# A change to a kernel

A Trainium2 kernel in Tile. Each change is traced through the code before it is run; then its result is given, and at the end why.

## The inputs

From the reference program:

~~~python
D_MODEL = 2048
BATCH = 1
SEQ = 256
DEPTH = 1
N_MIXERS = 3
N_HEADS = 16
HEAD_DIM = D_MODEL // N_HEADS
D_FF = 4 * D_MODEL
CONV_WIDTH = 31
MOBA_BLOCK = 256
MOBA_TOPK = 3
MOBA_Q_CHUNK = 16
FOX_Q_BLOCK = 128
NORM_EPS = 1e-6
NEG_INF = -1e30
LAYER_MIXERS = tuple(i % N_MIXERS for i in range(DEPTH))
N_CONV = LAYER_MIXERS.count(0)
N_MOBA = LAYER_MIXERS.count(1)
N_FOX = LAYER_MIXERS.count(2)
kernel_name = 'hybrid_conv_moba_fox_decoder'
_drawn_inputs = setup_inputs
def setup_inputs(seed: int = 0) -> dict:
    key = jax.random.key(seed)
    ks = iter(jax.random.split(key, 32))
    d = D_MODEL
    sd = d ** -0.5
    return {
        'x': _normal(next(ks), (BATCH, SEQ, d), 1.0),
        'c': _normal(next(ks), (BATCH, d), 1.0),
        'norm1_g': 1.0 + _normal(next(ks), (DEPTH, d), 0.02),
        'norm2_g': 1.0 + _normal(next(ks), (DEPTH, d), 0.02),
        'mod_w': _normal(next(ks), (DEPTH, d, 6 * d), 0.5 * sd),
        'mod_b': _normal(next(ks), (DEPTH, 6 * d), 0.02),
        'mlp_w1': _normal(next(ks), (DEPTH, d, D_FF), sd),
        'mlp_w2': _normal(next(ks), (DEPTH, D_FF, d), D_FF ** -0.5),
        'conv_w_in': _normal(next(ks), (N_CONV, d, 2 * d), sd),
        'conv_b_in': _normal(next(ks), (N_CONV, 2 * d), 0.02),
        'conv_dw_w': _normal(next(ks), (N_CONV, CONV_WIDTH, d), CONV_WIDTH ** -0.5),
        'conv_dw_b': _normal(next(ks), (N_CONV, d), 0.02),
        'conv_ln_g': 1.0 + _normal(next(ks), (N_CONV, d), 0.02),
        'conv_ln_b': _normal(next(ks), (N_CONV, d), 0.02),
        'conv_w_out': _normal(next(ks), (N_CONV, d, d), sd),
        'conv_b_out': _normal(next(ks), (N_CONV, d), 0.02),
        'moba_w_qkv': _normal(next(ks), (N_MOBA, d, 3 * d), sd),
        'moba_q_g': 1.0 + _normal(next(ks), (N_MOBA, HEAD_DIM), 0.02),
        'moba_k_g': 1.0 + _normal(next(ks), (N_MOBA, HEAD_DIM), 0.02),
        'moba_w_o': _normal(next(ks), (N_MOBA, d, d), sd),
        'fox_w_in': _normal(next(ks), (N_FOX, d, 4 * d + N_HEADS), sd),
        'fox_b_f': 2.0 + _normal(next(ks), (N_FOX, N_HEADS), 0.5),
        'fox_q_g': 1.0 + _normal(next(ks), (N_FOX, HEAD_DIM), 0.02),
        'fox_k_g': 1.0 + _normal(next(ks), (N_FOX, HEAD_DIM), 0.02),
        'fox_w_o': _normal(next(ks), (N_FOX, d, d), sd),
    }
def setup_inputs(seed=0):
    import zlib
    import numpy as np
    out = dict(_drawn_inputs(seed))
    spreads = {}
    factors = {'norm1_g': 4.607,
     'norm2_g': 3.335,
     'conv_b_in': 4.783,
     'conv_ln_g': 4.246,
     'conv_ln_b': 4.767,
     'conv_b_out': 2.942,
     'conv_dw_b': 7.004}
    for name, (base, spread) in spreads.items():
        noise = np.random.default_rng([zlib.crc32(name.encode()), seed]).standard_normal(out[name].shape)
        drawn = base * np.exp(spread * noise) if base else spread * noise
        out[name] = jnp.asarray(drawn.astype(out[name].dtype))
    for name, factor in factors.items():
        out[name] = (out[name] * factor).astype(out[name].dtype)
    return out
~~~

## The kernel

This version passes the check below. Lines that stand in the diff are not repeated here, as marked.

~~~python
from contextlib import ExitStack
import concourse.bass as bass
import concourse.tile as tile
from concourse import mybir
from concourse._compat import with_exitstack
F32 = mybir.dt.float32
F32R = mybir.dt.float32r
AF = mybir.ActivationFunctionType
ALU = mybir.AluOpType
PSUM = bass.MemoryType.PSUM
P = 128
T = 256
D = 2048
KT = D // P
FF = 4 * D
QUARTERS = FF // D
TAPS = 31
PAD = TAPS - 1
EPS = 1e-6
VEC = {}
_at = 0
# ... lines 22 to 34 stand in the diff
    acts = ctx.enter_context(tc.tile_pool(name="acts", bufs=1))
    tmp = ctx.enter_context(tc.tile_pool(name="tmp", bufs=2))
    ps = ctx.enter_context(tc.tile_pool(name="ps", bufs=2, space=PSUM))
    v = const.tile([P, NVEC], F32, name="v")
    nc.scalar.dma_start(v, vec)
    def col(name, j=0, n=1):
        at = VEC[name] + j
        return v[:, at : at + n]
    xs = []
    for i in range(4):
        t = acts.tile([P, 4, T], F32, name=f"x{i}")
        nc.scalar.dma_start(t, x[:, 4 * i : 4 * i + 4, :])
        xs.append(t)
    def xt(k):
        return xs[k // 4][:, k % 4, :]
    ones = const.tile([P, P], F32, name="ones")
# ... lines 51 to 217 stand in the diff
    def cv(k):
# ... lines 219 to 361 stand in the diff
    import concourse.bacc as bacc
    from concourse.bass_utils import run_bass_kernel_spmd
    def cols(a):
        return np.asarray(a).reshape(-1, P).T
    def blocks(w):
# ... lines 367 to 379 stand in the diff
        "w2": blocks(np.asarray(mlp_w2)[0]),
    }
    nc = bacc.Bacc("TRN2", target_bir_lowering=False, num_devices=1)
    aps = [nc.dram_tensor(n, a.shape, F32, kind="ExternalInput").ap() for n, a in arrays.items()]
    out = nc.dram_tensor("out", (P, KT, T), F32, kind="ExternalOutput").ap()
    with tile.TileContext(nc) as tc:
        conv_block(tc, *aps, out)
    r = run_bass_kernel_spmd(nc, [arrays], core_ids=[0])
    y = r.results[0]["out"]
    return np.ascontiguousarray(y.transpose(1, 0, 2).reshape(D, T).T)[None]
~~~

## The check

Each version is built for the chip and then run in the instruction-level simulator with its race detector on. The run must end, and the outputs must be finite and agree with the reference within bounds. A version can fail by a data race, a semaphore race, a deadlock, NaN or inf, wrong values, a read of memory that it has not written, or a refusal by the build. The simulator fills memory that was never written with NaN and refuses most reads of bytes that still belong to an earlier tile. Tile gives a tile its slot at its first write; tiles of one tag take their slots in the order in which the code first writes them, while other ready work may be reordered; a deadlock over slots is found when the kernel is built.

## Change 1, to the kernel above

~~~diff
--- before.py
+++ after.py
@@ -22,13 +22,31 @@
 for _name, _n in (
     ("c", KT), ("n1g", KT), ("n2g", KT), ("modb", 6 * KT), ("b_in", 2 * KT),
     ("dwb", KT), ("lng", KT), ("lnb", KT), ("b_out", KT), ("dww", KT * TAPS),
+    ("pick", 4), ("ident", P), ("fold", 2 * P),
 ):
     VEC[_name] = _at
     _at += _n
 NVEC = _at
 SH1, SC1, G1, SH2, SC2, G2 = range(6)
+GROUPS = [[4 * SH1 + b, 4 * SC1 + b] for b in range(4)]
+GROUPS += [[4 * w + b for b in range(n)] for w, n in ((G1, 4), (SH2, 4), (SC2, 2), (G2, 1))]
+ROWS = [nb for g in GROUPS for nb in g]
+COLS = [SC2 * KT + k for k in range(8, KT)] + [G2 * KT + k for k in range(4, KT)]
+RAW = 5
+SEQUENCE = [0, 1, 2, 14] + list(range(3, 14)) + [15]
+POOL_TILES = (14,)
+PE_TILES = (15,)
+DVE_GROUPS = [[0], [1, 2], [3, 4], [5, 6], [7, 8], [9, 10], [11, 12], [13]]
+SHIFT = 3
+SHIFTED = 5
+STAT_AT = {8: 0, 12: 1}
+LATE_IN = [1] * 15 + [10]
+TAIL = [4, 3, 3]
+LATE_OUT = [3] * 8
+CONV_RATE = 30
+POOL_RATE = 1
 @with_exitstack
-def conv_block(ctx: ExitStack, tc: tile.TileContext, x, vec, mod_w, w_in, w_out, w1, w2, out):
+def conv_block(ctx: ExitStack, tc: tile.TileContext, x, vec, c_row, mod_r, mod_c, w_in, w_out, w1, w2, out):
     nc = tc.nc
     const = ctx.enter_context(tc.tile_pool(name="const", bufs=1))
     wts = ctx.enter_context(tc.tile_pool(name="wts", bufs=1))
@@ -51,167 +69,223 @@
     nc.gpsimd.memset(ones, 1.0)
     eps = const.tile([P, 1], F32, name="eps")
     nc.gpsimd.memset(eps, EPS)
-    cz = const.tile([P, KT, 32], F32, name="cz")
+    cz = const.tile([P, KT, 35], F32, name="cz")
     nc.gpsimd.memset(cz, 0.0)
-    nc.scalar.activation(cz[:, :, 0], col("c", 0, KT), AF.Silu)
+    nc.scalar.activation(cz[:, :, 3], col("c", 0, KT), AF.Silu)
     modc = const.tile([P, 6 * KT], F32, name="modc")
-    amp = const.tile([P, KT], F32, name="amp")
+    amps = {w: const.tile([P, KT], F32, name=f"amp{w}") for w in (SC1, SC2)}
+    warm = const.tile([P, 1], F32, name="warm")
+    def table(func):
+        nc.scalar.activation(warm, eps, func)
     raw = {}
     parts = {}
-    def load_w(key, src):
-        raw[key] = wts.tile([P, KT, P], F32, name="raw", bufs=5)
-        nc.sync.dma_start(raw[key], src)
+    order = []
+    state = {"loaded": 0, "used": 0}
+    def source(key):
+        kind = key[0]
+        if kind == "mod":
+            return mod_r[ROWS.index(key[1]), key[2]]
+        if kind == "col":
+            return mod_c[COLS.index(key[1])]
+        if kind == "in":
+            return w_in[key[1] + key[2] * KT]
+        if kind == "out":
+            return w_out[2 * key[1] + key[2]]
+        if kind == "up":
+            return w1[key[1] * KT + 2 * key[2] + key[3]]
+        if kind == "down":
+            return w2[2 * key[2] + key[3], key[1]]
+        return c_row
+    def top_up(ahead=RAW):
+        while state["loaded"] < min(state["used"] + ahead, len(order)):
+            key = order[state["loaded"]]
+            raw[key] = wts.tile([P, KT, P], F32, name="raw", bufs=RAW)
+            nc.sync.dma_start(raw[key], source(key))
+            state["loaded"] += 1
+    def take(key):
+        assert order[state["used"]] == key, (order[state["used"]], key)
+        state["used"] += 1
+        top_up(RAW + 1)
+        return raw.pop(key)
+    HALF = KT // 2
     def split_w(key, engine):
-        hi = wts.tile([P, KT, P], F32R, name="hi", bufs=3)
-        lo = wts.tile([P, KT, P], F32R, name="lo", bufs=3)
-        w = raw.pop(key)
-        nc.scalar.activation(hi, w, AF.Copy)
-        engine.tensor_tensor(lo, w, hi.bitcast(F32), op=ALU.subtract)
-        parts[key] = hi, lo
-    hl = {}
-    def new_hl(k):
-        hl[k] = acts.tile([P, 2 * T], F32R, name="hl", bufs=KT)
-        return hl[k]
-    def split_act(dst, src, engine=None):
-        nc.scalar.activation(dst[..., 0:T], src, AF.Copy)
-        (engine or nc.vector).tensor_tensor(
-            dst[..., T : 2 * T], src, dst[..., 0:T].bitcast(F32), op=ALU.subtract
-        )
-    def mm(p, c, key, moving):
-        hi, lo = parts.pop(key)
-        for k in range(KT):
-            nc.tensor.matmul(p[:, c, :], hi[:, k, :], moving(k), start=(k == 0), stop=(k == KT - 1))
+        w = take(key)
+        halves = []
+        for h in range(2):
+            ks = slice(h * HALF, (h + 1) * HALF)
+            hi = wts.tile([P, HALF, P], F32R, name="hi", bufs=6)
+            lo = wts.tile([P, HALF, P], F32R, name="lo", bufs=6)
+            nc.scalar.activation(hi, w[:, ks, :], AF.Copy)
+            engine.tensor_tensor(lo, w[:, ks, :], hi.bitcast(F32), op=ALU.subtract)
+            halves.append((hi, lo))
+        parts[key] = halves
+    def split_act(dst, src):
+        nc.scalar.activation(dst[:, :, 0:T], src, AF.Copy)
+        nc.vector.tensor_tensor(dst[:, :, T : 2 * T], src, dst[:, :, 0:T].bitcast(F32), op=ALU.subtract)
+    def mm(p, c, key, acts_of, ks=range(KT)):
+        halves = parts[key]
+        for k in ks:
+            hi, lo = halves[k // HALF]
+            m = acts_of[k // 2][:, k % 2, :]
+            nc.tensor.matmul(p[:, c, :], hi[:, k % HALF, :], m, start=(k == 0), stop=(k == KT - 1))
             nc.tensor.matmul(
-                p[:, c, T : 2 * T], lo[:, k, :], moving(k)[:, 0:T], start=False, stop=(k == KT - 1),
+                p[:, c, T : 2 * T], lo[:, k % HALF, :], m[:, 0:T], start=False, stop=(k == KT - 1),
                 skip_group_check=True,
             )
-    row_ps = {}
+    row_ps = []
     pending = []
     def mod_chunk(nb, kg):
-        w = raw.pop(("mod", nb, kg))
-        if kg == 0:
-            row_ps[nb] = ps.tile([P, 512], F32, name="row", bufs=1)
+        w = take(("mod", nb, kg))
+        group = next(g for g in GROUPS if nb in g)
+        b = group.index(nb)
+        begin, end = b == 0 and kg == 0, b == len(group) - 1 and kg == 3
+        if begin:
+            row_ps.append(ps.tile([P, 512], F32, name="row", bufs=1))
         for k in range(4):
             nc.tensor.matmul(
-                row_ps[nb][32 * k : 32 * k + 32, :], cz[:, 4 * kg + k, :], w[:, 512 * k // 128 : 512 * (k + 1) // 128, :],
-                start=(kg == 0), stop=(kg == 3),
+                row_ps[0][32 * k : 32 * k + 32, :], cz[:, 4 * kg + k, 3 - b : 35 - b], w[:, 4 * k : 4 * k + 4, :],
+                start=begin, stop=end,
             )
-        if kg == 3:
+        if end:
             r = tmp.tile([P, 512], F32, name="rowsb", bufs=1)
-            nc.scalar.activation(r, row_ps.pop(nb), AF.Copy)
-            pending.append((nb, r))
+            nc.scalar.activation(r, row_ps.pop(), AF.Copy)
+            pending.append((group, r))
+    def mod_bias(at, n, src):
+        cs = slice(at, at + n)
+        nc.vector.tensor_tensor(modc[:, cs], src, col("modb", at, n), op=ALU.add)
+        which, k = divmod(at, KT)
+        if which in amps:
+            g = col("n1g" if which == SC1 else "n2g", k, n)
+            nc.vector.scalar_tensor_tensor(amps[which][:, k : k + n], modc[:, cs], 1.0, g, op0=ALU.add, op1=ALU.mult)
+        elif which in (G1, G2):
+            nc.vector.tensor_scalar(modc[:, cs], modc[:, cs], 1.0, None, op0=ALU.add)
     def mod_finish():
         while pending:
-            nb, r = pending.pop(0)
-            p = ps.tile([P, 512], F32, name="small", bufs=1)
+            group, r = pending.pop(0)
+            n = len(group)
+            p = ps.tile([P, 512], F32, name="row", bufs=1)
             for j in range(4):
-                nc.tensor.matmul(p[:, j : j + 1], r[:, j * P : (j + 1) * P], ones[:, 0:1], start=True, stop=True)
-            cs = slice(4 * nb, 4 * nb + 4)
-            nc.vector.tensor_tensor(modc[:, cs], p[:, 0:4], col("modb", 4 * nb, 4), op=ALU.add)
-            if nb // 4 in (SC1, SC2):
-                g = col("n1g" if nb // 4 == SC1 else "n2g", 4 * (nb % 4), 4)
-                o = amp[:, 4 * (nb % 4) : 4 * (nb % 4) + 4]
-                nc.vector.scalar_tensor_tensor(o, modc[:, cs], 1.0, g, op0=ALU.add, op1=ALU.mult)
-            elif nb // 4 in (G1, G2):
-                nc.vector.tensor_scalar(modc[:, cs], modc[:, cs], 1.0, None, op0=ALU.add)
+                nc.tensor.matmul(
+                    p[:, n * j : n * j + n], r[:, j * P : (j + 1) * P], col("pick", 0, n), start=True, stop=True
+                )
+            for b, nb in enumerate(group):
+                mod_bias(4 * nb, 4, p[:, 0 : 4 * n].rearrange("p (j n) -> p n j", n=n)[:, b, :])
+    def mod_col(at):
+        w = take(("col", at)).rearrange("p k n -> p (k n)")
+        cb = state["cb"]
+        nc.vector.scalar_tensor_tensor(
+            w, w, 1.0, cb, op0=ALU.mult, op1=ALU.mult, accum_out=modc[:, at : at + 1]
+        )
+    def mods(keys):
+        for key in keys:
+            if key[0] == "mod":
+                mod_chunk(*key[1:])
+            elif key[0] == "col":
+                mod_col(key[1])
+            else:
+                state["cb"] = take(key).rearrange("p k n -> p (k n)")
+                nc.scalar.activation(state["cb"], state["cb"], AF.Silu)
     def mcol(which, k):
         return modc[:, which * KT + k : which * KT + k + 1]
-    def column_sum(tiles):
-        p = ps.tile([P, 512], F32, name="small", bufs=1)
+    def column_sum(p, tiles, first=True, last=True):
         for i, s in enumerate(tiles):
-            nc.tensor.matmul(p[:, 0:T], ones, s, start=(i == 0), stop=(i == len(tiles) - 1))
-        return p[:, 0:T]
-    def rsqrt_of(total):
-        sd = tmp.tile([P, T], F32, name="sd", bufs=1)
-        ms = tmp.tile([P, T], F32, name="ms", bufs=1)
+            nc.tensor.matmul(
+                p, ones, s, start=first and i == 0, stop=last and i == len(tiles) - 1
+            )
+    def inverse_root(sd, ms):
         r = tmp.tile([P, T], F32, name="r", bufs=1)
         q = tmp.tile([P, T], F32, name="q", bufs=1)
-        nc.scalar.activation(sd, total, AF.Sqrt, bias=eps, scale=1.0 / D)
-        nc.vector.tensor_scalar(ms, total, 1.0 / D, EPS, op0=ALU.mult, op1=ALU.add)
         nc.vector.reciprocal(r, sd)
         nc.vector.tensor_tensor(q, r, r, op=ALU.mult)
         nc.vector.tensor_tensor(q, q, ms, op=ALU.mult)
         nc.vector.tensor_scalar(q, q, -0.5, 1.5, op0=ALU.mult, op1=ALU.add)
         nc.vector.tensor_tensor(r, r, q, op=ALU.mult)
         return r
-    def sum_of_squares(src):
+    def rms_factor(total):
+        sd = tmp.tile([P, T], F32, name="sd", bufs=1)
+        ms = tmp.tile([P, T], F32, name="ms", bufs=1)
+        nc.scalar.activation(sd, total, AF.Sqrt, bias=eps, scale=1.0 / D)
+        nc.vector.tensor_scalar(ms, total, 1.0 / D, EPS, op0=ALU.mult, op1=ALU.add)
+        return inverse_root(sd, ms)
+    def two():
+        return tmp.tile([P, 2, T], F32, name="two", bufs=6)
+    def pair_of(tiles, k2):
+        return tiles[k2 // 2][:, 2 * (k2 % 2) : 2 * (k2 % 2) + 2, :]
+    def spread(r):
+        return r[:, None, :].to_broadcast([P, 2, T])
+    hl = [None] * HALF
+    def new_hl(k2):
+        hl[k2] = acts.tile([P, 2, 2 * T], F32R, name="hl", bufs=HALF)
+        return hl[k2]
+    def modulate(k2, r, sh, sc):
+        n = two()
+        h = two()
+        nc.vector.tensor_tensor(n, pair_of(xs, k2), spread(r), op=ALU.mult)
+        for c in range(2):
+            k = 2 * k2 + c
+            nc.scalar.activation(h[:, c, :], n[:, c, :], AF.Identity, bias=mcol(sh, k), scale=amps[sc][:, k : k + 1])
+        split_act(new_hl(k2), h)
+    def squares(src):
         s = tmp.tile([P, 4, T], F32, name="sq", bufs=1)
         nc.scalar.activation(s, src, AF.Square)
         return s
-    def modulate(k, r, sh):
-        n = tmp.tile([P, T], F32, name="n", bufs=2)
-        h = tmp.tile([P, T], F32, name="h", bufs=2)
-        nc.vector.tensor_tensor(n, xt(k), r, op=ALU.mult)
-        nc.vector.tensor_scalar(h, n, amp[:, k : k + 1], mcol(sh, k), op0=ALU.mult, op1=ALU.add)
-        split_act(new_hl(k), h)
-    items = []
-    for b in range(4):
-        for nb in (SH1 * 4 + b, SC1 * 4 + b):
-            items += [("mod", nb, kg) for kg in range(4)]
-    late = [("mod", G1 * 4 + b, kg) for b in range(4) for kg in range(4)]
-    late += [("mod", 4 * w + b, kg) for b in range(4) for w in (SH2, SC2) for kg in range(4)]
-    last = [("mod", G2 * 4 + b, kg) for b in range(4) for kg in range(4)]
-    for i in range(KT):
-        items.append(("in", i))
-        n = (i + 1) * 3 // 2 - i * 3 // 2
-        items += late[:n]
-        late = late[n:]
-    for i in range(KT // 2):
-        items.append(("out", i))
-        items += late[:3]
-        late = late[3:]
-    assert not late
+    first = [("mod", 4 * w + b, kg) for b in range(4) for w in (SH1, SC1) for kg in range(4)]
+    late = [("mod", 4 * G1 + b, kg) for b in range(4) for kg in range(4)]
+    late += [("mod", 4 * SH2 + b, kg) for b in range(4) for kg in range(4)]
+    late += [("mod", 4 * SC2 + b, kg) for b in range(2) for kg in range(4)]
+    late += [("c",)] + [("col", SC2 * KT + k) for k in range(8, KT)]
+    last = [("mod", 4 * G2, kg) for kg in range(4)] + [("col", G2 * KT + k) for k in range(4, KT)]
+    jobs = [("in", i) for i in SEQUENCE] + [("out", i) for i in range(HALF)]
     for q in range(QUARTERS):
-        for i in range(KT // 2):
-            items.append(("up", q, i))
-            items += last[:2]
-            last = last[2:]
-        for i in range(KT // 2):
-            items.append(("down", q, i))
-    def chunks(item):
-        if item[0] == "mod":
-            return [(item, mod_w[item[1], item[2]])]
-        if item[0] == "in":
-            i = item[1]
-            return [(item + (0,), w_in[i]), (item + (1,), w_in[KT + i])]
-        if item[0] == "out":
-            return [(item + (c,), w_out[2 * item[1] + c]) for c in range(2)]
-        if item[0] == "up":
-            return [(item + (c,), w1[item[1] * KT + 2 * item[2] + c]) for c in range(2)]
-        return [(item + (c,), w2[2 * item[2] + c, item[1]]) for c in range(2)]
-    loads = [c for it in items for c in chunks(it)]
-    state = {"loaded": 0, "split": 0, "live": 0}
-    splits = [c[0] for it in items if it[0] != "mod" for c in chunks(it)]
-    order = {c[0]: i for i, c in enumerate(loads)}
-    def load_until(n):
-        while state["loaded"] < min(n, len(loads)):
-            load_w(*loads[state["loaded"]])
-            state["loaded"] += 1
-    def engine_for(key):
-        return nc.gpsimd if key[0] in ("in", "out") else nc.vector
-    def split_until(n):
-        while state["split"] < min(n, len(splits)):
-            key = splits[state["split"]]
-            load_until(order[key] + 1)
-            split_w(key, engine_for(key))
-            state["split"] += 1
+        jobs += [("up", q, i) for i in range(HALF)] + [("down", q, i) for i in range(HALF)]
+    quota = {("in", i): n for i, n in zip(SEQUENCE, LATE_IN)}
+    quota.update({("out", i): LATE_OUT[i] for i in range(HALF)})
+    after = {}
+    for job in jobs:
+        n = quota.get(job, 0)
+        after[job], late = late[:n], late[n:]
+        if job[:2] == ("up", 0):
+            after[job], last = last[:2], last[2:]
+    assert not late and not last
+    order += first[:16] + [jobs[0] + (c,) for c in range(2)]
+    order += first[16:24] + [jobs[1] + (0,)]
+    order += first[24:] + [jobs[1] + (1,)]
+    for n, job in enumerate(jobs):
+        if 0 < n < len(jobs) - 1:
+            order += [jobs[n + 1] + (c,) for c in range(2)]
+        order += after[job]
+    def splits(job):
+        for c in range(2):
+            on_pool = job[0] == "in" or (job[0] == "out" and job[1] < 2)
+            split_w(job + (c,), nc.gpsimd if on_pool else nc.vector)
     def evac(p):
-        t1 = tmp.tile([P, 2, T], F32, name="t1", bufs=2)
-        t2 = tmp.tile([P, 2, T], F32, name="t2", bufs=2)
+        t1 = two()
+        t2 = two()
         nc.scalar.activation(t1, p[:, :, T : 2 * T], AF.Copy)
         nc.vector.tensor_tensor(t2, p[:, :, 0:T], t1, op=ALU.add)
         return t2
-    s = sum_of_squares(xs[0])
-    sums = [s]
-    tot = None
+    top_up()
     p = ps.tile([P, 512], F32, name="small", bufs=1)
     for i in range(4):
-        s = sum_of_squares(xs[i])
-        for j in range(4):
-            nc.tensor.matmul(p[:, 0:T], ones, s[:, j, :], start=(i + j == 0), stop=(i + j == 6))
-    r1 = rsqrt_of(p[:, 0:T])
-    pos = 0
-    done = 0
+        s = squares(xs[i])
+        column_sum(p[:, 0:T], [s[:, j, :] for j in range(4)], i == 0, i == 3)
+    r1 = rms_factor(p[:, 0:T])
+    table(AF.Sigmoid)
+    p = ps.tile([P, 2, 2 * T], F32, name="mm", bufs=2)
+    for b in range(4):
+        mods(first[8 * b : 8 * b + 8])
+        mod_finish()
+        if b == 2:
+            split_w(jobs[1] + (0,), nc.vector)
+        modulate(2 * b, r1, SH1, SC1)
+        modulate(2 * b + 1, r1, SH1, SC1)
+        if b == 1:
+            split_w(jobs[0] + (0,), nc.vector)
+            split_w(jobs[0] + (1,), nc.vector)
+        for bb in {1: (0, 1), 2: (2,), 3: (3,)}.get(b, ()):
+            for c in range(2):
+                mm(p, c, jobs[0] + (c,), hl, range(4 * bb, 4 * bb + 4))
+    split_w(jobs[1] + (1,), nc.vector)
     conv_pool = tc.tile_pool(name="conv", bufs=1)
     cp = conv_pool.__enter__()
     cvs = [cp.tile([P, 4, T], F32, name=f"cv{i}") for i in range(4)]
@@ -219,143 +293,239 @@
         return cvs[k // 4][:, k % 4, :]
     u = {}
     conv_ops = []
-    def queue_conv(a):
-        accs = [ps.tile([P, 2, T], F32, name="acc", bufs=2) for _ in range(2)]
-        def tap(ct, j):
-            acc = accs[ct - a][:, j % 2, :]
-            src = u[ct][:, j : j + T]
-            w = col("dww", ct * TAPS + j)
-            if j < 2:
-                nc.vector.tensor_scalar(acc, src, w, None, op0=ALU.mult)
-            else:
-                nc.vector.scalar_tensor_tensor(acc, src, w, acc, op0=ALU.mult, op1=ALU.add)
-        def close(ct):
-            s = tmp.tile([P, T], F32, name="s", bufs=2)
-            nc.scalar.activation(s, accs[ct - a][:, 1, :], AF.Identity, bias=col("dwb", ct))
-            nc.vector.tensor_tensor(cv(ct), accs[ct - a][:, 0, :], s, op=ALU.add)
-        for j in range(0, TAPS):
-            for ct in (a, a + 1):
-                conv_ops.append((tap, ct, j))
-        conv_ops.append((close, a))
-        conv_ops.append((close, a + 1))
-    def run_conv(n):
-        for _ in range(min(n, len(conv_ops))):
-            f, *args = conv_ops.pop(0)
+    pool_ops = []
+    prod_ops = []
+    def tap_of(ct, j):
+        return u[ct][:, j : j + T], col("dww", ct * TAPS + j)
+    def tap(out, acc, ct, j):
+        s, w = tap_of(ct, j)
+        if acc is None and (ct < SHIFTED or j > 1):
+            nc.vector.tensor_scalar(out, s, w, None, op0=ALU.mult)
+        elif acc is None:
+            nc.vector.scalar_tensor_tensor(out, s, w, state["shift"], op0=ALU.mult, op1=ALU.add)
+        else:
+            nc.vector.scalar_tensor_tensor(out, s, w, acc, op0=ALU.mult, op1=ALU.add)
+    def first_tap(out, ct):
+        s, w = tap_of(ct, 0)
+        nc.scalar.activation(out, s, AF.Identity, scale=w, bias=col("dwb", ct))
+    def join(out, acc, s):
+        nc.vector.tensor_tensor(out, acc, s, op=ALU.add)
+    pre = {}
+    def queue_conv(cts):
+        banks = [ps.tile([P, 2, T], F32, name="acc", bufs=2) for _ in range(2)]
+        chains = {ct: [] for ct in cts}
+        for n in range(4):
+            chains[cts[n % len(cts)]].append(banks[n // 2][:, n % 2, :])
+        rest = {ct: tmp.tile([P, T], F32, name="rest", bufs=2) for ct in cts}
+        for j in range(1, TAPS):
+            for ct in cts:
+                c = chains[ct]
+                n = len(c)
+                if j == 2:
+                    before = pre.pop(ct)
+                elif j == 1 or j - 1 >= n:
+                    before = None if j - 1 < n else c[(j - 1) % n]
+                else:
+                    before = None
+                after = rest[ct] if j == TAPS - 1 else c[(j - 1) % n]
+                conv_ops.append((tap, after, before, ct, j))
+        for ct in cts:
+            c = chains[ct]
+            last = (TAPS - 2) % len(c)
+            todo = [a for n, a in enumerate(c) if n != last]
+            for a in todo[:-1]:
+                conv_ops.append((join, rest[ct], a, rest[ct]))
+            conv_ops.append((join, cv(ct), todo[-1], rest[ct]))
+    prods = {}
+    def pool_prods(ct, j):
+        pr = prods[ct, j] = cp.tile([P, 2, T], F32, name="pr", bufs=2)
+        for i in range(min(2, TAPS - j)):
+            s, w = tap_of(ct, j + i)
+            nc.scalar.activation(pr[:, i, :], s, AF.Identity, scale=w)
+    def pool_first(acc, ct):
+        first_tap(acc[:, 0, :], ct)
+        s, w = tap_of(ct, 1)
+        nc.scalar.activation(acc[:, 1, :], s, AF.Identity, scale=w)
+    def pool_add(acc, ct, j):
+        n = min(2, TAPS - j)
+        nc.gpsimd.tensor_tensor(acc[:, 0:n, :], acc[:, 0:n, :], prods.pop((ct, j))[:, 0:n, :], op=ALU.add)
+    def pool_close(acc, ct):
+        nc.gpsimd.tensor_tensor(cv(ct), acc[:, 0, :], acc[:, 1, :], op=ALU.add)
+    def shift(tiles, n):
+        nc.gpsimd.tensor_tensor(tiles, tiles, state["shift"][:, None, :].to_broadcast([P, n, T]), op=ALU.add)
+    def find_shift():
+        p = ps.tile([P, 512], F32, name="small", bufs=1)
+        column_sum(p[:, 0:T], [cv(k) for k in range(SHIFT)])
+        state["shift"] = cp.tile([P, T], F32, name="shift", bufs=1)
+        nc.scalar.activation(state["shift"], p[:, 0:T], AF.Copy, scale=-1.0 / (SHIFT * P))
+    def stats(b):
+        if b == 0:
+            state["stats"] = ps.tile([P, 512], F32, name="small", bufs=1)
+        s = squares(cvs[b])
+        for n in range(4):
+            src = (cvs[b], s)[n // 2][:, 2 * (n % 2) : 2 * (n % 2) + 2, :]
+            nc.tensor.matmul(
+                state["stats"][32 * n : 32 * n + 32, :], ones[:, 0:32], src, start=(b == 0), stop=(b == 3)
+            )
+    def queue_pool(ct):
+        acc = cp.tile([P, 2, T], F32, name="pacc", bufs=1)
+        prod_ops.append((pool_first, acc, ct))
+        for j in range(2, TAPS, 2):
+            prod_ops.append((pool_prods, ct, j))
+            pool_ops.append((pool_add, acc, ct, j))
+        pool_ops.append((pool_close, acc, ct))
+        pool_ops.append((shift, cv(ct)[:, None, :], 1))
+    def run(ops, n):
+        for _ in range(min(n, len(ops))):
+            f, *args = ops.pop(0)
             f(*args)
-    split_ahead = 0
-    for it in items[:32]:
-        load_until(order[it] + 5)
-        mod_chunk(*it[1:])
+    def diag_conv(ct):
+        p = ps.tile([P, 2, 2 * T], F32, name="mm", bufs=2)[:, 0, 0:T]
+        for j in range(TAPS):
+            s, w = tap_of(ct, j)
+            dg = cp.tile([P, P], F32, name="dg", bufs=5)
+            nc.gpsimd.tensor_scalar(dg, col("ident", 0, P), w, None, op0=ALU.mult)
+            nc.tensor.matmul(p, dg, s, start=(j == 0), stop=(j == TAPS - 1))
+        nc.scalar.activation(cv(ct), p, AF.Identity, bias=col("dwb", ct))
+    waiting = []
+    for n, job in enumerate(jobs):
+        if 0 < n < len(jobs) - 1:
+            splits(jobs[n + 1])
+        if n > 0:
+            p = ps.tile([P, 2, 2 * T], F32, name="mm", bufs=2)
+        kind, i = job[0], job[-1]
+        if kind == "up" and job[1:] == (0, 0):
+            for k2 in range(HALF):
+                modulate(k2, r2, SH2, SC2)
+        for c in range(2 if n > 0 else 0):
+            mm(p, c, job + (c,), u2 if kind == "down" else hl)
         mod_finish()
-        if it[1] // 4 == SC1 and it[2] == 3:
-            b = it[1] % 4
-            for k in range(4 * b, 4 * b + 4):
-                modulate(k, r1, SH1)
-    n_split = 2
-    split_until(n_split)
-    for it in items[32:]:
-        if it[0] == "mod":
-            load_until(order[it] + 4)
-            mod_chunk(*it[1:])
-            continue
-        n_split += 2
-        split_until(n_split)
-        p = ps.tile([P, 2, 2 * T], F32, name="mm", bufs=2)
-        if it[0] == "in":
-            i = it[1]
-            for c in range(2):
-                mm(p, c, it + (c,), lambda k: hl[k][:, :])
-            mod_finish()
+        if kind == "in":
             t2 = evac(p)
             sg = tmp.tile([P, T], F32, name="sg", bufs=2)
             nc.scalar.activation(sg, t2[:, 1, :], AF.Sigmoid, bias=col("b_in", KT + i))
-            u[i] = cp.tile([P, PAD + T], F32, name="u", bufs=6)
+            on_pool = i in POOL_TILES or i in PE_TILES
+            u[i] = cp.tile([P, PAD + T], F32, name="up" if on_pool else "u", bufs=1 if on_pool else 5)
             nc.gpsimd.memset(u[i][:, 0:PAD], 0.0)
             nc.vector.scalar_tensor_tensor(
                 u[i][:, PAD : PAD + T], t2[:, 0, :], col("b_in", i), sg, op0=ALU.add, op1=ALU.mult
             )
-            run_conv(32)
-            if i % 2 == 1:
-                queue_conv(i - 1)
-            if i == KT - 1:
-                run_conv(len(conv_ops))
-                mu_sum = column_sum([cv(k) for k in range(KT)])
-                mu = tmp.tile([P, T], F32, name="mu", bufs=1)
-                nc.scalar.activation(mu, mu_sum, AF.Copy, scale=1.0 / D)
-                var_ps = ps.tile([P, 512], F32, name="small", bufs=1)
-                for b in range(4):
-                    nc.vector.tensor_tensor(
-                        cvs[b], cvs[b], mu[:, None, :].to_broadcast([P, 4, T]), op=ALU.subtract
+            if i in POOL_TILES:
+                queue_pool(i)
+            elif i not in PE_TILES:
+                pre[i] = cp.tile([P, T], F32, name="pre", bufs=2)
+                first_tap(pre[i], i)
+                waiting.append(i)
+                if waiting == DVE_GROUPS[0]:
+                    queue_conv(DVE_GROUPS.pop(0))
+                    waiting = []
+            run(conv_ops, CONV_RATE)
+            run(pool_ops, len(prods))
+            run(prod_ops, POOL_RATE)
+            if n == 5:
+                find_shift()
+            if n == 7:
+                shift(cvs[0], 4)
+                shift(cvs[1][:, 0:1, :], 1)
+            if n in STAT_AT:
+                stats(STAT_AT[n])
+            if n < KT - 1:
+                mods(after[job])
+                continue
+            table(AF.Sqrt)
+            while pool_ops:
+                run(prod_ops, POOL_RATE)
+                run(pool_ops, POOL_RATE)
+            extra = list(after[job])
+            run(conv_ops, len(conv_ops) - 32)
+            stats(2)
+            for ct in PE_TILES:
+                diag_conv(ct)
+                shift(cv(ct)[:, None, :], 1)
+            mods(extra[: TAIL[0]])
+            run(conv_ops, len(conv_ops))
+            stats(3)
+            mods(extra[TAIL[0] : TAIL[0] + TAIL[1]])
+            sums = two()
+            nc.scalar.activation(sums, state["stats"].rearrange("p (j t) -> p j t", j=2), AF.Copy)
+            st = ps.tile([P, 512], F32, name="small", bufs=1)
+            for n in range(2):
+                for j in range(2):
+                    nc.tensor.matmul(
+                        st[:, n * T : n * T + T], col("fold", n * P, P), sums[:, j, :], start=(j == 0), stop=(j == 1)
                     )
-                    s = sum_of_squares(cvs[b])
-                    for j in range(4):
-                        nc.tensor.matmul(
-                            var_ps[:, 0:T], ones, s[:, j, :], start=(b + j == 0), stop=(b + j == 6)
-                        )
-                r = rsqrt_of(var_ps[:, 0:T])
-                for k in range(KT):
-                    e = tmp.tile([P, T], F32, name="n", bufs=2)
-                    f = tmp.tile([P, T], F32, name="h", bufs=2)
-                    nc.vector.tensor_tensor(e, cv(k), r, op=ALU.mult)
-                    nc.scalar.activation(f, e, AF.Silu, bias=col("lnb", k), scale=col("lng", k))
-                    split_act(new_hl(k), f)
-                conv_pool.__exit__(None, None, None)
-                sqacc = acts.tile([P, T], F32, name="sqacc")
-                mp = ctx.enter_context(tc.tile_pool(name="mlp", bufs=1))
-        elif it[0] == "out":
-            i = it[1]
-            for c in range(2):
-                mm(p, c, it + (c,), lambda k: hl[k][:, :])
-            mod_finish()
-            t1 = tmp.tile([P, 2, T], F32, name="t1", bufs=2)
-            t2 = tmp.tile([P, 2, T], F32, name="t2", bufs=2)
+            mods(extra[TAIL[0] + TAIL[1] :])
+            mu = tmp.tile([P, T], F32, name="mu", bufs=1)
+            mu2 = tmp.tile([P, T], F32, name="mu2", bufs=1)
+            ms = tmp.tile([P, T], F32, name="ms", bufs=1)
+            sd = tmp.tile([P, T], F32, name="sd", bufs=1)
+            nc.scalar.activation(mu, st[:, 0:T], AF.Copy, scale=1.0 / D)
+            nc.scalar.activation(mu2, st[:, 0:T], AF.Square, scale=1.0 / D)
+            nc.vector.tensor_scalar(ms, st[:, T : 2 * T], 1.0 / D, EPS, op0=ALU.mult, op1=ALU.add)
+            nc.vector.tensor_tensor(ms, ms, mu2, op=ALU.subtract)
+            nc.scalar.activation(sd, ms, AF.Sqrt)
+            table(AF.Silu)
+            r = inverse_root(sd, ms)
+            for k2 in range(HALF):
+                e = two()
+                f = two()
+                nc.gpsimd.tensor_tensor(e, pair_of(cvs, k2), spread(mu), op=ALU.subtract)
+                nc.vector.tensor_tensor(e, e, spread(r), op=ALU.mult)
+                for c in range(2):
+                    k = 2 * k2 + c
+                    nc.scalar.activation(f[:, c, :], e[:, c, :], AF.Silu, bias=col("lnb", k), scale=col("lng", k))
+                split_act(new_hl(k2), f)
+            conv_pool.__exit__(None, None, None)
+            sqacc = acts.tile([P, T], F32, name="sqacc")
+            mp = ctx.enter_context(tc.tile_pool(name="mlp", bufs=1))
+            u2 = [None] * HALF
+            continue
+        if kind == "out":
+            t1 = two()
+            t2 = two()
             for c in range(2):
                 nc.scalar.activation(
                     t1[:, c, :], p[:, c, T : 2 * T], AF.Identity, bias=col("b_out", 2 * i + c)
                 )
             nc.vector.tensor_tensor(t2, p[:, :, 0:T], t1, op=ALU.add)
+            ss = two()
             for c in range(2):
                 k = 2 * i + c
-                nc.vector.scalar_tensor_tensor(
-                    xt(k), t2[:, c, :], mcol(G1, k), xt(k), op0=ALU.mult, op1=ALU.add
-                )
-                s = tmp.tile([P, T], F32, name="s", bufs=2)
-                nc.scalar.activation(s, xt(k), AF.Square)
+                xk = pair_of(xs, i)[:, c, :]
+                nc.vector.scalar_tensor_tensor(xk, t2[:, c, :], mcol(G1, k), xk, op0=ALU.mult, op1=ALU.add)
+                nc.scalar.activation(ss[:, c, :], xk, AF.Square)
                 if k == 0:
-                    nc.gpsimd.tensor_copy(sqacc, s)
-                else:
-                    nc.gpsimd.tensor_tensor(sqacc, sqacc, s, op=ALU.add)
-            if i == KT // 2 - 1:
+                    nc.gpsimd.tensor_copy(sqacc, ss[:, c, :])
+                elif i < HALF - 1:
+                    nc.gpsimd.tensor_tensor(sqacc, sqacc, ss[:, c, :], op=ALU.add)
+            mods(after[job])
+            if i == 0:
+                pass
+            if i == HALF - 2:
+                table(AF.Sqrt)
+            if i == HALF - 1:
                 mod_finish()
-                ssq = column_sum([sqacc])
-                r2 = rsqrt_of(ssq)
-        elif it[0] == "up":
-            q, i = it[1:]
-            if q == 0 and i == 0:
+                mod_bias(SC2 * KT + 8, 8, modc[:, SC2 * KT + 8 : SC2 * KT + KT])
+                sp = ps.tile([P, 512], F32, name="small", bufs=1)
+                column_sum(sp[:, 0:T], [sqacc, ss[:, 0, :], ss[:, 1, :]])
+                r2 = rms_factor(sp[:, 0:T])
+        elif kind == "up":
+            t2 = evac(p)
+            a = two()
+            nc.vector.scalar_tensor_tensor(a, t2, 0.0, t2, op0=ALU.max, op1=ALU.mult)
+            u2[i] = mp.tile([P, 2, 2 * T], F32R, name="u2", bufs=HALF)
+            split_act(u2[i], a)
+            mods(after[job])
+            if job[1:] == (0, HALF - 1):
                 mod_finish()
-                for k in range(KT):
-                    modulate(k, r2, SH2)
-            for c in range(2):
-                mm(p, c, it + (c,), lambda k: hl[k][:, :])
-            mod_finish()
-            t2 = evac(p)
-            a = tmp.tile([P, 2, T], F32, name="a", bufs=2)
-            nc.vector.scalar_tensor_tensor(a, t2, 0.0, t2, op0=ALU.max, op1=ALU.mult)
-            u[i] = mp.tile([P, 2, 2 * T], F32R, name="u2", bufs=8)
-            split_act(u[i], a)
+                mod_bias(G2 * KT + 4, 12, modc[:, G2 * KT + 4 : G2 * KT + KT])
         else:
-            q, i = it[1:]
-            for c in range(2):
-                mm(p, c, it + (c,), lambda k: u[k // 2][:, k % 2, :])
-            mod_finish()
             t2 = evac(p)
             for c in range(2):
-                k = 2 * i + c
-                nc.vector.scalar_tensor_tensor(
-                    xt(k), t2[:, c, :], mcol(G2, k), xt(k), op0=ALU.mult, op1=ALU.add
-                )
-            if q == QUARTERS - 1 and i % 2 == 1:
-                nc.sync.dma_start(out[:, 2 * i - 2 : 2 * i + 2, :], xs[i // 2])
+                xk = pair_of(xs, i)[:, c, :]
+                nc.vector.scalar_tensor_tensor(xk, t2[:, c, :], mcol(G2, 2 * i + c), xk, op0=ALU.mult, op1=ALU.add)
+            if job[1] == QUARTERS - 1:
+                nc.sync.dma_start(out[:, 2 * i : 2 * i + 2, :], pair_of(xs, i))
 def kernel(x, c, norm1_g, norm2_g, mod_w, mod_b, mlp_w1, mlp_w2, conv_w_in, conv_b_in, conv_dw_w,
            conv_dw_b, conv_ln_g, conv_ln_b, conv_w_out, conv_b_out, **unused):
     import numpy as np
@@ -367,13 +537,20 @@
         kk, n = w.shape
         return np.ascontiguousarray(w.reshape(kk // D, KT, P, n // P, P).transpose(3, 0, 2, 1, 4))
     dww = np.asarray(conv_dw_w)[0].reshape(TAPS, KT, P).transpose(2, 1, 0).reshape(P, KT * TAPS)
+    pick = np.tile(np.eye(32, 4, dtype=np.float32), (4, 1))
+    fold = np.zeros((P, 2 * P), np.float32)
+    fold[: P // 2, :P] = fold[P // 2 :, P:] = 1.0 / 32
+    m = np.asarray(mod_w)[0]
+    mod_r = m.reshape(4, 4, P, 24, 512).transpose(3, 0, 2, 1, 4)[ROWS]
+    mod_c = m.T.reshape(6 * KT, P, D)[COLS]
     arrays = {
         "x": np.ascontiguousarray(np.asarray(x)[0].T.reshape(KT, P, T).transpose(1, 0, 2)),
         "vec": np.ascontiguousarray(np.concatenate(
             [cols(c), cols(norm1_g), cols(norm2_g), cols(mod_b), cols(conv_b_in), cols(conv_dw_b),
-             cols(conv_ln_g), cols(conv_ln_b), cols(conv_b_out), dww], axis=1)),
-        "mod_w": np.ascontiguousarray(
-            np.asarray(mod_w)[0].reshape(4, 4, P, 24, 512).transpose(3, 0, 2, 1, 4).reshape(24, 4, P, KT, P)),
+             cols(conv_ln_g), cols(conv_ln_b), cols(conv_b_out), dww, pick, np.eye(P, dtype=np.float32), fold], axis=1)),
+        "c_row": np.ascontiguousarray(np.broadcast_to(np.asarray(c).reshape(1, KT, P), (P, KT, P))),
+        "mod_r": np.ascontiguousarray(mod_r.reshape(len(ROWS), 4, P, KT, P)),
+        "mod_c": np.ascontiguousarray(mod_c.reshape(len(COLS), P, KT, P)),
         "w_in": blocks(np.asarray(conv_w_in)[0])[:, 0],
         "w_out": blocks(np.asarray(conv_w_out)[0])[:, 0],
         "w1": blocks(np.asarray(mlp_w1)[0])[:, 0],
~~~

### Trace

**1. Hunks in order.**
- Header: `pick`, `ident` and `fold` extend `vec`. It adds groups, quotas and `SEQUENCE`.
- Constants: `cz` grows to 35 columns, and `amps` and `warm` appear.
- Weights: one `order` list feeds tag `raw` (5 slots). `hi`/`lo` become half tiles with 6 slots each.
- Modulation: `mod_chunk` accumulates a whole group in one PSUM tile `row` (1 slot) and evacuates it to `rowsb` (1 slot). `mod_finish` now also takes its `p` from `row`. `mod_col` is new.
- Norms, `two` (6 slots) and paired `hl` (8 slots).
- Job lists and start-up.
- Convolution: chains in `acc`, a Pool tile, a TensorE tile, the shift and the statistics.
- The out, up and down bodies, and the host arrays.

**2. Space.** PSUM: `row` 1 bank, `small` 1, `mm` 2×2, `acc` 2, so 8 of 8.
SBUF bytes per partition:
- const: v 1124×4=4496→4512, ones 512, cz 2240, modc 384, amps 128, eps and warm 64, sum 7840.
- acts: 16384+32768+1024=50176.
- wts: 40960+24576+24576=90112.
- tmp: rowsb 2048, sd/ms/r/q 4096, two 12288, sq 4096, sg 2048, rest 2048, mu/mu2 2048, sum 28672.
- conv: cvs 16384, u 5760, up 1152, pre 2048, pr 4096, shift 1024, pacc 2048, dg 2560, sum 35072.

It fits by about 1,000 bytes, even with `sqacc` counted beside conv. With mlp (32768) in place of conv the total is 209568.

**3. Does a group accumulate correctly?** Silu(c) sits at column 3 of `cz`. The window `3 - b : 35 - b` puts it at column b, so chunk b lands on partition 32k+b and adds zeros elsewhere. `start=begin` is raised once per quadrant k, each on its own 32 partitions. The Trainium skill's PSUM page makes the clear per bank × quadrant, so the four quadrants are independent. `pick`, an eye(32,4) tiled four times, sums the quadrants per b. The values are sound.

**4. Start-up.** For each b, `mods(first[8 * b : 8 * b + 8])` runs exactly one group of 8 chunks. `end` is true on the eighth, and `mod_finish()` follows at once. On tag `row` the order is row_ps, p, row_ps, p. Each row_ps is read into `rowsb` and freed before p is written. Job 0's matmuls at b=1 use hl[0..3], at b=2 hl[4..5] and at b=3 hl[6..7], all written by then.

**5. Late quotas.** `late` holds 16 G1 chunks (0–15), 16 SH2 (16–31), 8 SC2 (32–39), `c` (40) and 8 columns (41–48), 49 in all. `LATE_IN` sums to 25 and `LATE_OUT` to 24, so the assert holds. Jobs n=0..14 take indices 0..14. Job n=15 takes 15..24 as `extra`.

**6. Is `mod_finish` always between the end of one group and the start of the next?** At n=15 `mod_finish()` runs right after the matmuls, while chunk 15 is still ahead, so nothing of G1 is pending. Then `mods(extra[: TAIL[0]])` runs chunks 15, 16, 17 and 18.
- Chunk 15 is (4·G1+3, kg 3), so `end` holds. `nc.scalar.activation(r, row_ps.pop(), AF.Copy)` fills the one `rowsb` slot, and r(G1) goes to `pending`.
- Chunk 16 is (4·SH2, kg 0), so `begin` holds. A new `row` tile, row_ps(SH2), is first written.

The later `mods` calls of that job run 19..24 and call no `mod_finish`.

**7. The next finish.** Job out 0 calls `mod_finish()` after its matmuls. It takes `p = ps.tile([P, 512], F32, name="row", bufs=1)` and issues matmuls that read r(G1). The `row` slot belongs to row_ps(SH2). That tile still has chunks 25–27 (out 0), 28–30 (out 1) and 31 (out 2) to receive, and after them its evacuation. Tiles of one tag are first written in code order, so p comes after row_ps(SH2) and needs its release.

**8. Can reordering drain it?** The chunk matmuls up to 31 do not need p and may run ahead. The release of row_ps(SH2) then needs its last reader, the ACT copy into r(SH2). That r is `tmp.tile([P, 512], F32, name="rowsb", bufs=1)`, whose only slot holds r(G1). The only readers of r(G1) are the `pick` matmuls in step 7, and they write p. The chain closes:
- p waits for row_ps(SH2) to be released;
- row_ps(SH2) waits for the copy into r(SH2);
- r(SH2) waits for r(G1) to be released;
- r(G1) waits for the matmuls into p.

No order of ready work breaks this, since each edge is a slot or a data dependence. Before the change p lay on `small`, outside the cycle.

**9. Remaining places: convolution queue.** Group sizes give 33, 62×6 and 33 operations. With 30 run per job, cv(0..2) are complete by n=4, before `find_shift` at n=5. cv(3) and cv(4) finish at the head of n=7's run, before their shift. The first use of `state["shift"]` in a tap is group [5,6], queued at n=7. At n=15, 13 operations remain, so `len(conv_ops) - 32` is negative and that run does nothing; the later full run finishes them. A tap or join has at most one PSUM input.

**10. Tag `up`, one slot.** u[14] has 16 product operations, of which 12 are issued by n=14, and then u[15] is written. Its memset must wait for the last products, which appear later in the code. Those need only `pr` slots and Pool adds, none of which depends on u[15]. They can be scheduled ahead, so no cycle arises here.

**11. Tag `raw`.** `cb` holds one slot from chunk 40 into the up jobs. Slots come from a free pool, so four remain and loads keep moving. `hi`/`lo` would want 8 halves against 6, but the waiting splits are released by the current job's matmuls, which do not need them.

**12. Weighing.** The cycle among `row` and `rowsb` follows from fixed quotas and appears on every schedule. It is met when slots are assigned during the build, before anything executes. No other fault was found ahead of it. The forecast is a deadlock over slots, with the G1 finish stuck behind the open SH2 group.

Verdict before the run: it deadlocks (chance of passing: 4 in 100).

### Result

The version deadlocked.

~~~text
DeadlockException: Deadlock detected!
Tile row_3001 (needed by I-3002, InstMatmult from kernel.py::168) is waiting for a slot of tag 'row' (without tag= or offset=, a tile's tag is its name) of pool 'ps' (bufs=1); all of that tag's slots are held by row_2743.
Tile mm_3297 (needed by I-3298, InstMatmult from kernel.py::130) is waiting for a slot of tag 'mm' (without tag= or offset=, a tile's tag is its name) of pool 'ps' (bufs=2); all of that tag's slots are held by mm_3064, mm_3179.
Tile rowsb_3262 (needed by I-3263, InstActivation from kernel.py::151) is waiting for a slot of tag 'rowsb' (without tag= or offset=, a tile's tag is its name) of pool 'tmp' (bufs=1); all of that tag's slots are held by rowsb_2739.
Tile hi_3289 (needed by I-3291, InstActivation from kernel.py::118) is waiting for a slot of tag 'hi' (without tag= or offset=, a tile's tag is its name) of pool 'wts' (bufs=6); all of that tag's slots are held by hi_3161, hi_3165, hi_3171, hi_3175, hi_3279, hi_3283.
Tile raw_3264 (needed by I-3265, InstDMACopy from kernel.py::103) is waiting for a slot of tag 'raw' (without tag= or offset=, a tile's tag is its name) of pool 'wts' (bufs=5); all of that tag's slots are held by raw_3141, raw_3147, raw_3159, raw_3169, raw_3256.
If the tiles on a line above must be live at the same time, raise bufs= for their tag or give some of them another tag.
  line 562, in kernel: with tile.TileContext(nc) as tc:
~~~

## Trying a fix

Steps 6 to 8 found it: row_3001 is the finish's `p`, row_2743 the open SH2 accumulation, rowsb_2739 G1's copy and rowsb_3262 SH2's. Chunks 31 and 32, both in out 2, repeat it. Moving `p` off `row` mends both.

~~~diff
--- before.py
+++ after.py
@@ -164,5 +164,5 @@
             group, r = pending.pop(0)
             n = len(group)
-            p = ps.tile([P, 512], F32, name="row", bufs=1)
+            p = ps.tile([P, 512], F32, name="small", bufs=1)
             for j in range(4):
                 nc.tensor.matmul(
~~~

With `p` on `small`, a pending `rowsb` can be read while the next group still holds `row`, so the cycle opens. PSUM stays at 8 banks. The risk is `small`, held by `stats` from n=8 to n=15; no finish has anything pending there, and `st` is read before out 0. The finishes in out 0, 3 and 5 precede `sp`, the one in up 2 follows it. A numerical fault hidden so far remains possible, but none shows. Chance of passing: 88 in 100.

The patched version passed the check.

The forecast held. The run confirms that with `p` on `small` no slot cycle remains, also at chunks 31 and 32, and that the values agree within bounds; the patched version was not run on a chip. The patch cures the fault. It gives up the move of `p` to `row`, so finishes share `small` with `st` and `sp`. Another place would be `mod_chunk`: a finish before a new group's first write.

## Why change 1 failed

The deciding rule comes from the check's description: a slot is given at first write, in code order within a tag. With one slot each for `row` and `rowsb`, and with `p` on `row` as well, the old group's finish must come before the next group's first write to `row`. Before the change `p` lay on `small`, so the reads that free `rowsb` never waited for an open accumulation in `row`.

On a chip. The build stops while the instructions are being ordered, so no program exists and nothing reaches a chip.

The trace in hindsight. The forecast before the first run was right, and steps 6 to 8 decided it. The 49 late items, the 13 leftover convolution operations and the 12 issued products all recount. Step 6 stops at the first crossing; the end of SH2 and the begin of SC2 in one `mods` call of `out` job 2 would have been the next, but the build stopped before it could be tested. The patched version leaves the lines of steps 3, 10 and 11 as they were, and its pass bears out the values and the absence of a cycle there.

To carry over. When a change makes an accumulator and its later reduction share a one-slot tag, with the data between them in another one-slot tag, walk the work quotas to each group boundary. Check that the old group's reduction comes before the new group's first write, at every boundary and not just the first; otherwise move it there, give the reduction a tag of its own or one that is free at that point, or raise the slots of one of the two tags where there is room.
